# Transformer block: attention, pooling, gated merge and top-2 expert mixture

A Trainium2 kernel in Tile, and a series of changes to it. Each change is traced through the code, then its result is given.

The kernel normalises and modulates tokens and context, runs eight-head attention with a pooling branch, merges both through gates, and routes 256 tokens to two of 32 experts each. Weights stream from DRAM through the `ring` pools; the products with `w_in`, `w_attn`, `w_pool` and `w_out` split operands into `F32R` high and low parts and use three matmuls, `mm3`. TensorE accumulates in the PSUM tags `acc`, `two` and `tmp`, while Vector and Scalar evacuate it and, with GpSimd, normalise and build routing masks. The expert loop loads two experts ahead through `wtile`, gathers tokens with one-hot matrices and scatters results into `ya`; ranks beyond 64 are handled by `overflow` in a runtime branch. Tile derives all semaphores from tile accesses and gives each tile a slot at its first write.

## The inputs

The reference program's inputs, by name, type and shape:

~~~text
x: float32 [1, 256, 1024]
c: float32 [1, 1024]
ctx: float32 [1, 256, 1024]
c_ctx: float32 [1024]
ln_in_g: float32 [1024]
ln_in_b: float32 [1024]
w_mod: float32 [1, 1024, 6144]
b_mod: float32 [1, 6144]
w_in: float32 [1, 1024, 4096]
rpb: float32 [1, 8, 15, 31]
w_pool_grp: float32 [1, 4, 128, 128]
pool_scale: float32 [1, 512]
w_attn_proj: float32 [1, 512, 1024]
w_pool_proj: float32 [1, 512, 1024]
w_out: float32 [1, 1024, 1024]
ln1_g: float32 [1, 1024]
ln1_b: float32 [1, 1024]
w_router_group: float32 [1, 1024, 4]
b_router_group: float32 [1, 4]
w_router_expert: float32 [1, 1024, 32]
b_router_expert: float32 [1, 32]
w_expert_gate: float32 [1, 32, 1024, 512]
w_expert_up: float32 [1, 32, 1024, 512]
w_expert_down: float32 [1, 32, 512, 1024]
ln2_g: float32 [1, 1024]
ln2_b: float32 [1, 1024]
~~~

## The kernel

This version passes the check below.

~~~python
from contextlib import ExitStack
import concourse.bass as bass
import concourse.tile as tile
from concourse import mybir
from concourse.bass import ds
from concourse._compat import with_exitstack
F32 = mybir.dt.float32
F32R = mybir.dt.float32r
BF = mybir.dt.bfloat16
I32 = mybir.dt.int32
AF = mybir.ActivationFunctionType
OP = mybir.AluOpType
AX = mybir.AxisListType
PSUM = bass.MemoryType.PSUM
D = 1024
KD = 8
T = 256
H = 8
NE = 32
FE = 512
CAP = 64
OV = 25
EG = 2
ALPHA = 2.0 ** 0.25
EPS = 1e-5
NEG = -1e30
WINS = (2, 4, 8, 16)
PIECES = (slice(0, 512), slice(512, 768), slice(768, 1024))
@with_exitstack
def block_kernel(ctx, tc, x, cx, cols, rows, gate_bias, bands, w_mod, w_in, bias, w_grp, w_attn, w_pool, w_out,
                 w_rg, w_re, b_r, w_gate, w_up, w_down, out):
    nc = tc.nc
    P = 128
    keep = ctx.enter_context(tc.tile_pool(name="keep", bufs=1))
    longs = ExitStack()
    N = longs.enter_context(tc.tile_pool(name="N", bufs=1))
    ring = ctx.enter_context(tc.tile_pool(name="ring", bufs=8, side="right"))
    ps = ctx.enter_context(tc.tile_pool(name="ps", bufs=1, space=PSUM))
    V = nc.vector
    def acc(name):
        return ps.tile([P, 512], F32, tag="acc", bufs=4, name=name)
    def two(name):
        return ps.tile([P, 512], F32, tag="two", bufs=2, name=name)
    def tmpb(name):
        return ps.tile([P, 512], F32, tag="tmp", bufs=2, name=name)
    def big(shape, name):
        return ring.tile(shape, F32, tag="big", name=name)
    def split(hi, lo, src, low=None):
        nc.scalar.copy(hi, src)
        (low or V).tensor_sub(lo, src, hi.bitcast(F32))
    def mm3(o, ws, i0, ms, j0, start, stop):
        for n, (a, b) in enumerate(((0, 0), (0, 1), (1, 0))):
            nc.tensor.matmul(o, lhsT=ws[a][i0], rhs=ms[b][j0], start=start and n == 0, stop=stop and n == 2,
                             skip_group_check=True)
    def flat(t):
        return t.rearrange("p a b -> p (a b)")
    ALL = slice(None)
    colt = keep.tile([P, 84], F32, name="colt")
    nc.sync.dma_start(colt, cols)
    G_IN, B_IN, B_SH, B_SC, C_LAT, C_CTX, L1G, L1B, B_SH2, B_SC2, P_SC = range(0, 88, 8)
    ident = keep.tile([P, P], F32, name="ident")
    nc.gpsimd.memset(ident, 1.0)
    nc.gpsimd.affine_select(ident, ident, pattern=[[1, P]], compare_op=OP.is_equal, fill=0.0, base=0,
                            channel_multiplier=-1)
    epst = keep.tile([P, 1], F32, name="epst")
    nc.gpsimd.memset(epst, EPS)
    selc = N.tile([P, 2], F32, name="selc")
    nc.gpsimd.tensor_add(selc, ident[:, 0:2], ident[:, 32:34])
    nc.gpsimd.tensor_add(selc, selc, ident[:, 64:66])
    nc.gpsimd.tensor_add(selc, selc, ident[:, 96:98])
    ones = N.tile([P, P], F32, name="ones")
    nc.gpsimd.memset(ones, 1.0)
    onesb = N.tile([P, P], BF, name="onesb")
    nc.gpsimd.memset(onesb, 1.0)
    before = N.tile([P, P], BF, name="before")
    nc.gpsimd.affine_select(before, onesb, pattern=[[1, P]], compare_op=OP.is_gt, fill=0.0, base=0,
                            channel_multiplier=-1)
    iota = keep.tile([P, CAP], F32, name="iota")
    nc.gpsimd.iota(iota, pattern=[[1, CAP]], base=1, channel_multiplier=0, allow_small_or_imprecise_dtypes=True)
    zeros = N.tile([P, 256], F32, name="zeros")
    nc.gpsimd.memset(zeros, 0.0)
    rev = N.tile([P, NE], F32, name="rev")
    nc.gpsimd.iota(rev, pattern=[[-1, NE]], base=NE, channel_multiplier=0, allow_small_or_imprecise_dtypes=True)
    hrow = [N.tile([P, D], F32, name=f"hrow{i}") for i in range(2)]
    g2b = keep.tile([P, D], F32, name="g2b")
    sil = N.tile([P, KD, 32], F32, name="sil")
    kv = keep.tile([P, 8, 512], F32, tag="k16", name="kv")
    kT, vr = kv[:, 0:4, :], kv[:, 4:8, :]
    xbs = ExitStack()
    XB = xbs.enter_context(tc.tile_pool(name="XB", bufs=2))
    wss = ExitStack()
    W = wss.enter_context(tc.tile_pool(name="W", bufs=4))
    xas = ExitStack()
    XA = xas.enter_context(tc.tile_pool(name="XA", bufs=2))
    gts = ExitStack()
    G = gts.enter_context(tc.tile_pool(name="G", bufs=1))
    atts = ExitStack()
    Q = atts.enter_context(tc.tile_pool(name="Q", bufs=1))
    S1 = atts.enter_context(tc.tile_pool(name="S1", bufs=2))
    ctxs = ExitStack()
    C = ctxs.enter_context(tc.tile_pool(name="C", bufs=2))
    def x4(X, name, dt=F32):
        return X.tile([P, D], dt, tag="x4", bufs=2, name=name)
    def moments(src, name):
        st = keep.tile([P, 2, 6], F32, tag="st", bufs=2, name=name + "st")
        for i in range(2):
            V.bn_stats(st[:, i, :], src[i])
        mv = keep.tile([P, 4], F32, tag="mv", bufs=4, name=name + "mv")
        V.bn_aggr(mv[:, 0:2], flat(st))
        nc.scalar.activation(mv[:, 2:3], mv[:, 1:2], AF.Sqrt, bias=epst, scale=1.0)
        V.reciprocal(mv[:, 3:4], mv[:, 2:3])
        return mv
    def halves(t):
        return [t[:, 512 * j:512 * j + 512] for j in range(2)]
    V.memset(sil, 0.0)
    for j, c0 in enumerate((C_LAT, C_CTX)):
        with tc.high_priority():
            nc.scalar.activation(sil[:, :, j], colt[:, c0:c0 + 8], AF.Silu)
    mu4 = N.tile([P, 4], F32, name="mu4")
    with tc.high_priority():
        nc.scalar.activation(mu4[:, 0:1], epst, AF.Sqrt)
    w_in_k = w_in.rearrange("(k p) f -> p k f", p=P)
    w_mod_k = w_mod.rearrange("(k p) f -> p k f", p=P)
    wqs, wms = {}, {}
    def load_mod(k):
        wms[k] = big([P, KD, 2, P], f"wm{k}")
        for s in range(2):
            nc.sync.dma_start(wms[k][:, :, s, :], w_mod_k[:, :, D * s + P * k:D * s + P * k + P])
    def load_qk(k):
        if k % 2 == 0:
            wqs[k] = wqs[k + 1] = big([P, 2, D], f"wq{k}")
        nc.sync.dma_start(wqs[k][:, k % 2, :], w_in_k[:, k, 0:D])
    xn = []
    load_mod(0)
    for i in range(4):
        t = x4((XA, XB)[i // 2], f"xn{i}")
        nc.sync.dma_start(t, (x if i < 2 else cx)[P * (i % 2):P * (i % 2) + P, :])
        xn.append(t)
    load_qk(0)
    def normalise(i):
        mv = moments(halves(xn[i]), f"x{i}")
        if i % 2:
            V.tensor_scalar(xn[i], xn[i], mv[:, 0:1], mv[:, 3:4], op0=OP.subtract, op1=OP.mult)
        else:
            V.scalar_tensor_tensor(mv[:, 2:3], mv[:, 0:1], -1.0, mv[:, 3:4], op0=OP.mult, op1=OP.mult)
            nc.scalar.activation(xn[i], xn[i], AF.Identity, bias=mv[:, 2:3], scale=mv[:, 3:4])
    def wsplit(src, name, low=None):
        hi = W.tile([P, 512], F32R, tag="whi", name=name + "h")
        lo = W.tile([P, 512], F32R, tag="wlo", name=name + "l")
        split(hi, lo, src, low)
        return hi, lo
    hL = G.tile([P, 2, KD, 256], F32R, name="hL")
    hC = C.tile([P, 2, KD, 256], F32R, bufs=1, name="hC")
    hTs = [(t[:, 0], t[:, 1]) for t in (hL, hC)]
    qa = [two(f"qa{i}") for i in range(2)]
    ka = [acc(f"ka{i}") for i in range(4)]
    bst = Q.tile([P, H, 6, 64], F32, name="bst")
    qT = Q.tile([P, 4, 256], F32, name="qT")
    def modulation(k):
        if k:
            load_mod(k)
            load_qk(k)
        wm = wms[k]
        pm = tmpb(f"pm{k}")
        for j in range(KD):
            g = j % 4
            nc.tensor.matmul(pm[32 * g:32 * g + 32, 0:256], lhsT=sil[:, j, :], rhs=wm[:, j], start=j < 4,
                             stop=j >= 4)
        pms = C.tile([P, 2, P], F32, tag="pms", name=f"pms{k}")
        V.tensor_copy(flat(pms), pm[:, 0:256])
        for s in range(2):
            nc.tensor.matmul(pm[:, 256 + 2 * s:258 + 2 * s], lhsT=pms[:, s, :], rhs=selc, start=True, stop=True)
        mc = C.tile([P, 2, 2], F32, tag="mc", name=f"mc{k}")
        V.tensor_scalar(mc[:, 0], pm[:, 256:258], colt[:, B_SH + k:B_SH + k + 1], None, op0=OP.add)
        V.tensor_scalar(mc[:, 1], pm[:, 258:260], colt[:, B_SC + k:B_SC + k + 1], 1.0, op0=OP.add, op1=OP.add)
        sc = C.tile([P, 2, 2], F32, tag="sc", name=f"sc{k}")
        V.scalar_tensor_tensor(sc[:, 0], mc[:, 1], colt[:, B_IN + k:B_IN + k + 1], mc[:, 0], op0=OP.mult,
                               op1=OP.add)
        V.tensor_scalar(sc[:, 1], mc[:, 1], colt[:, G_IN + k:G_IN + k + 1], None, op0=OP.mult)
        return sc
    def modulate(k, sc, js):
        pt = tmpb(f"pt{k}{js[0]}")
        hm = C.tile([P, 512], F32, tag="hm", name=f"hm{k}{js[0]}")
        for i in range(2 * js[0], 2 * js[-1] + 2):
            nc.tensor.transpose(pt[:, P * i:P * i + P], xn[i][:, P * k:P * k + P], ident)
        for j in js:
            hs = slice(256 * j, 256 * j + 256)
            V.tensor_scalar(hm[:, hs], pt[:, hs], sc[:, 1, j:j + 1], sc[:, 0, j:j + 1], op0=OP.mult, op1=OP.add)
            split(hTs[j][0][:, k, :], hTs[j][1][:, k, :], hm[:, hs])
    def queries_keys(k):
        ws = wsplit(wqs[k][:, k % 2, 0:512], f"wqs{k}")
        for m in range(4):
            mm3(qa[m // 2][:, 256 * (m % 2):256 * (m % 2) + 256], ws, (ALL, slice(P * m, P * m + P)),
                hTs[0], (ALL, k), k == 0 and m % 2 == 0, k == 7)
        ws = wsplit(wqs[k][:, k % 2, 512:1024], f"wks{k}")
        for m in range(4):
            for j in range(2):
                mm3(ka[m][:, 256 * j:256 * j + 256], ws, (ALL, slice(P * m, P * m + P)), hTs[j], (ALL, k),
                    k == 0 and j == 0, k == 7)
    sc0 = modulation(0)
    for i in range(2):
        normalise(i)
    modulate(0, sc0, (0,))
    for i in range(2, 4):
        normalise(i)
    modulate(0, sc0, (1,))
    for k in range(KD):
        if k + 1 < KD:
            modulate(k + 1, modulation(k + 1), (0, 1))
        queries_keys(k)
    for i in range(2):
        nc.scalar.activation(flat(qT[:, 2 * i:2 * i + 2, :]), qa[i], AF.Copy, scale=0.125)
    for m in range(4):
        V.tensor_copy(kT[:, m, :], ka[m])
    nc.sync.dma_start(bst, bias)
    for r in range(2):
        b = bst[64 * r:64 * r + 64]
        v = b[:, :, :, 0:48].rearrange("p h j c -> p (h j) c")
        nc.gpsimd.affine_select(v, v, pattern=[[0, 48], [1, 48]], compare_op=OP.is_ge, fill=NEG, base=8,
                                channel_multiplier=-1)
        v = b[:, :, :, 16:64].rearrange("p h j c -> p (h j) c")
        nc.gpsimd.affine_select(v, v, pattern=[[0, 48], [-1, 48]], compare_op=OP.is_ge, fill=NEG, base=7 - 16,
                                channel_multiplier=1)
    gin, bin_ = (N.tile([P, D], F32, tag=f"bc{i}", name=f"gb{i}") for i in range(2))
    for i, t in enumerate((gin, bin_)):
        nc.sync.dma_start(t, rows[:, D * i:D * i + D].to_broadcast([P, D]))
    for i in range(2):
        nc.gpsimd.tensor_mul(hrow[i], xn[i], gin)
        nc.gpsimd.tensor_add(hrow[i], hrow[i], bin_)
    G2c = keep.tile([P, KD], F32, name="G2c")
    B2c = keep.tile([P, KD], F32, name="B2c")
    shc = N.tile([P, KD], F32, name="shc")
    scc = N.tile([P, KD], F32, name="scc")
    gbias = N.tile([P, 2, 256], F32, name="gbias")
    for j in range(4):
        nc.sync.dma_start(gbias[32 * j:32 * j + 1], gate_bias[j:j + 1])
    sums = []
    def mod_sum(n, E=V):
        wm = big([P, KD, 256], f"wr{n}")
        nc.sync.dma_start(wm, w_mod_k[:, :, 2048 + 256 * n:2304 + 256 * n])
        ms = N.tile([P, 256], F32, tag="ms", bufs=2, name=f"ms{n}")
        if E is V:
            V.tensor_scalar(ms, wm[:, 0, :], sil[:, 0, 0:1], None, op0=OP.mult)
            for k in range(1, KD):
                V.scalar_tensor_tensor(ms, wm[:, k, :], sil[:, k, 0:1], ms, op0=OP.mult, op1=OP.add)
        else:
            E.tensor_mul(wm, wm, sil[:, :, 0:1].to_broadcast([P, KD, 256]))
            for h in (4, 2):
                E.tensor_add(wm[:, 0:h], wm[:, 0:h], wm[:, h:2 * h])
            E.tensor_add(ms, wm[:, 0], wm[:, 1])
        if n // 4 in (0, 3):
            p = 32 * (n % 4)
            E.tensor_add(ms[p:p + 1], ms[p:p + 1], gbias[p:p + 1, n // 12])
        sums.append((n, ms))
    def mod_use():
        if not sums:
            return
        n, ms = sums.pop(0)
        if n // 4 in (0, 3):
            pb = tmpb(f"pb{n}")[:, 0:256]
            nc.tensor.matmul(pb, lhsT=ones, rhs=ms, start=True, stop=True)
            nc.scalar.copy((g2b if n // 4 else g1b)[:, 256 * (n % 4):256 * (n % 4) + 256], pb)
            return
        pb = tmpb(f"pb{n}")[:, 0:2]
        for kk in range(2):
            nc.tensor.matmul(pb[:, kk:kk + 1], lhsT=ms.rearrange("q (p kk) -> q kk p", kk=2)[:, kk, :],
                             rhs=ones[:, 0:1], start=True, stop=True)
        c = slice(2 * (n % 4), 2 * (n % 4) + 2)
        def cc(base):
            return colt[:, base + 2 * (n % 4):base + 2 * (n % 4) + 2]
        if n // 4 == 1:
            V.tensor_add(shc[:, c], pb, cc(B_SH2))
        else:
            V.tensor_add(scc[:, c], pb, cc(B_SC2))
            V.scalar_tensor_tensor(G2c[:, c], scc[:, c], 1.0, cc(L1G), op0=OP.add, op1=OP.mult)
            V.scalar_tensor_tensor(B2c[:, c], scc[:, c], 1.0, cc(L1B), op0=OP.add, op1=OP.mult)
            V.tensor_add(B2c[:, c], B2c[:, c], shc[:, c])
    def scores(n):
        tt, h = n // 8, n % 8
        hr = slice(64 * (h % 2), 64 * (h % 2) + 64)
        s = two(f"s{n}")
        nc.tensor.matmul(s, lhsT=qT[hr, h // 2, P * tt:P * tt + P], rhs=kT[hr, h // 2, :], start=True, stop=True)
        sb = S1.tile([P, 512], F32, tag="sb", bufs=4, name=f"sb{n}")
        mx = S1.tile([P, 8], F32, tag="mx", bufs=6, name=f"mx{n}")
        V.tensor_tensor_reduce(sb[:, 0:256], s[:, 0:256], flat(bst[:, h, 2 - 2 * tt:6 - 2 * tt, :]), 1.0,
                               -3.0e38, OP.add, OP.max, mx[:, 0:1])
        V.tensor_tensor_reduce(sb[:, 256:512], s[:, 256:512], zeros, 1.0, mx[:, 0:1], OP.add, OP.max, mx[:, 1:2])
        V.tensor_scalar(mx[:, 2:3], mx[:, 1:2], -1.0, None, op0=OP.mult)
        nc.scalar.activation(sb, sb, AF.Exp, bias=mx[:, 2:3], scale=1.0, accum_out=mx[:, 3:4])
        V.reciprocal(mx[:, 4:5], mx[:, 3:4])
        V.tensor_scalar(sb, sb, mx[:, 4:5], None, op0=OP.mult)
        sbs[n] = sb
    def turn_p(n):
        sb = sbs.pop(n)
        pt = tmpb(f"ptt{n}")
        for j in range(4):
            nc.tensor.transpose(pt[:, P * j:P * j + P], sb[:, P * j:P * j + P], ident)
        t = S.tile([P, 4, P], F32, tag="pT", bufs=4, name=f"pT{n}")
        nc.scalar.copy(flat(t), pt)
        pTs[n] = t
    sbs, done = {}, [3]
    for n in range(done[0]):
        scores(n)
    g1b = N.tile([P, D], F32, tag="bc0", name="g1b")
    va = [acc(f"va{i}") for i in range(4)]
    for k in range(KD):
        if k % 4 == 0:
            wv = big([P, 4, 512], f"wv{k}")
            nc.sync.dma_start(wv, w_in_k[:, k:k + 4, 1024:1536])
        mod_use()
        if k % 2 == 1:
            mod_sum(k // 2)
        ws = wsplit(wv[:, k % 4, :], f"wvs{k}")
        for i in range(4):
            mm3(va[i], hTs[i // 2], (ALL, k, slice(P * (i % 2), P * (i % 2) + P)), ws, (ALL, ALL), k == 0, k == 7)
    mod_use()
    for i in range(4):
        nc.scalar.copy(vr[:, i, :], va[i])
    ctxs.close()
    scrs = ExitStack()
    S = scrs.enter_context(tc.tile_pool(name="S", bufs=2))
    yaT = [x4(XA, f"yaT{i}", F32R).rearrange("p (k t) -> p k t", k=4) for i in range(2)]
    pTs = {}
    for i in range(16):
        for n in range(done[0], min(i + 3, 16)):
            scores(n)
        done[0] = max(done[0], min(i + 3, 16))
        turn_p(i)
        if i % 2 == 0:
            continue
        tt, m = i // 8, i % 8 // 2
        ts = slice(P * tt, P * tt + P)
        if m == 0:
            mod_use()
        if m == 1:
            mod_sum(4 + tt, nc.gpsimd)
        po = tmpb(f"po{tt}{m}")
        for j in range(4):
            for r in range(2):
                nc.tensor.matmul(po[64 * r:64 * r + 64, 0:P],
                                 lhsT=vr[:, j, 128 * m + 64 * r:128 * m + 64 * r + 64], rhs=pTs[i - 1 + r][:, j, :],
                                 start=j == 0, stop=j == 3)
        split(yaT[0][:, m, ts], yaT[1][:, m, ts], po[:, 0:P])
    scrs.close()
    atts.close()
    B = gts.enter_context(tc.tile_pool(name="B", bufs=1))
    ring2 = ctx.enter_context(tc.tile_pool(name="ring2", bufs=4, side="right"))
    wpa = keep.tile([P, 4, D], F32, tag="k16", name="wpa")
    band = big([P, 4, 2, 256], "band")
    nc.sync.dma_start(band, bands)
    ur = B.tile([P, 2, 512], F32, name="ur")
    ua = [two(f"ua{i}") for i in range(2)]
    for k in range(KD):
        if k % 4 == 0:
            wu = big([P, 4, 512], f"wu{k}")
            nc.sync.dma_start(wu, w_in_k[:, k:k + 4, 1536:2048])
        mod_use()
        if k in (1, 4):
            mod_sum(6 + k // 4)
        ws = wsplit(wu[:, k % 4, :], f"wus{k}")
        for i in range(2):
            mm3(ua[i], hTs[0], (ALL, k, slice(P * i, P * i + P)), ws, (ALL, ALL), k == 0, k == 7)
    for i in range(2):
        nc.scalar.copy(ur[:, i, :], ua[i])
    wgt = B.tile([P, 4, P], F32, name="wgt")
    nc.sync.dma_start(wgt, w_grp.rearrange("g i o -> i g o"))
    ypT = [x4(XB, f"ypT{i}", F32R).rearrange("p (k t) -> p k t", k=4) for i in range(2)]
    for g in range(4):
        pp = tmpb(f"pp{g}")
        for i in range(2):
            nc.tensor.matmul(pp[:, 0:256], lhsT=ur[:, i, P * g:P * g + P], rhs=band[:, g, i, :], start=i == 0,
                             stop=i == 1)
        pd = B.tile([P, 256], F32, tag="pd", bufs=2, name=f"pd{g}")
        nc.scalar.copy(pd, pp[:, 0:256])
        pq = tmpb(f"pq{g}")
        nc.tensor.matmul(pq[:, 0:256], lhsT=wgt[:, g, :], rhs=pd, start=True, stop=True)
        py = B.tile([P, 256], F32, tag="pd", bufs=2, name=f"py{g}")
        nc.scalar.activation(py, pq[:, 0:256], AF.Copy, scale=colt[:, P_SC + g:P_SC + g + 1])
        split(ypT[0][:, g, :], ypT[1][:, g, :], py)
    sg = [ring2.tile([P, KD, 256], F32, tag="big2", name=f"sg{b}") for b in range(2)]
    for b in range(2):
        ga = [acc(f"ga{b}{i}") for i in range(4)]
        for k in range(KD):
            if k % 2 == 0:
                wg = big([P, 2, D], f"wg{b}{k}")
                nc.sync.dma_start(wg, w_in_k[:, k:k + 2, 2048 + D * b:2048 + D * b + D])
            for j in range(2):
                ws = wsplit(wg[:, k % 2, 512 * j:512 * j + 512], f"wgs{b}{k}{j}", nc.gpsimd if j > b else V)
                for m in range(4):
                    mm3(ga[2 * j + m // 2][:, 256 * (m % 2):256 * (m % 2) + 256], ws,
                        (ALL, slice(P * m, P * m + P)), hTs[0], (ALL, k), k == 0 and m % 2 == 0, k == 7)
            mod_use()
            if k in ((0, 2, 4, 6), (2, 5))[b]:
                mod_sum(8 + k // 2 if b == 0 else 12 + k // 4)
        for i in range(4):
            nc.scalar.activation(flat(sg[b][:, 2 * i:2 * i + 2, :]), ga[i], AF.Sigmoid)
    gts.close()
    ring3 = ctx.enter_context(tc.tile_pool(name="ring3", bufs=3, side="right"))
    for b, w in enumerate((w_attn, w_pool)):
        wk = w.rearrange("(k p) f -> p k f", p=P)
        pj = [acc(f"pj{b}{i}") for i in range(4)]
        for k in range(4):
            if k % 2 == 0:
                wp = big([P, 2, D], f"wp{b}{k}") if b else wpa[:, k:k + 2, :]
                nc.sync.dma_start(wp, wk[:, k:k + 2, :])
            for j in range(2):
                ws = wsplit(wp[:, k % 2, 512 * j:512 * j + 512], f"wps{b}{k}{j}")
                for m in range(4):
                    mm3(pj[2 * j + m // 2][:, 256 * (m % 2):256 * (m % 2) + 256], ws,
                        (ALL, slice(P * m, P * m + P)), (yaT, ypT)[b], (ALL, k),
                        k == 0 and m % 2 == 0, k == 3)
            mod_use()
            if k == 1:
                mod_sum(14 + b)
        if b == 0:
            xas.close()
            ring5 = ctx.enter_context(tc.tile_pool(name="ring5", bufs=1, side="right"))
        if b == 1:
            mT = keep.tile([P, 2, KD, 256], F32R, tag="k16", name="mT")
        for i in range(4):
            s = flat(sg[b][:, 2 * i:2 * i + 2, :])
            V.tensor_mul(s, pj[i], s)
            if b == 1:
                o = flat(sg[0][:, 2 * i:2 * i + 2, :])
                nc.gpsimd.tensor_add(o, o, s)
                split(flat(mT[:, 0, 2 * i:2 * i + 2, :]), flat(mT[:, 1, 2 * i:2 * i + 2, :]), o)
    rw = N.tile([P, D], F32, tag="bc1", name="rw")
    wr, GW, BW = (rw[:, 288 * i:288 * i + 288].rearrange("p (k e) -> p k e", k=KD) for i in range(3))
    wr4 = wr.rearrange("p (a b) e -> p a b e", a=4)
    for w, e in ((w_rg, slice(0, 4)), (w_re, slice(4, 36))):
        for a in range(4):
            nc.sync.dma_start(wr4[:, a, :, e], w.rearrange("(a p b) e -> a p b e", a=4, b=2)[a])
    V.tensor_mul(GW, wr, G2c.unsqueeze(2).to_broadcast([P, KD, 36]))
    V.tensor_mul(BW, wr, B2c.unsqueeze(2).to_broadcast([P, KD, 36]))
    gb = N.tile([P, 72], F32, name="gb")
    for i, t in enumerate((GW, BW)):
        V.tensor_reduce(gb[:, 36 * i:36 * i + 36], t.rearrange("p k e -> p e k"), axis=AX.X, op=OP.add)
    brow = N.tile([1, 36], F32, name="brow")
    nc.sync.dma_start(brow, b_r)
    V.tensor_add(gb[0:1, 36:72], gb[0:1, 36:72], brow)
    pgb = tmpb("pgb")[:, 0:72]
    nc.tensor.matmul(pgb, lhsT=ones, rhs=gb, start=True, stop=True)
    gbs = N.tile([P, 72], F32, name="gbs")
    V.tensor_copy(gbs, pgb)
    w_out_k = w_out.rearrange("(k p) f -> p k f", p=P)
    pls = [two(f"pl{i}") for i in range(2)]
    rT = [x4(XB, f"rT{j}").rearrange("p (k t) -> p k t", k=4) for j in range(2)]
    mT2 = (mT[:, 0], mT[:, 1])
    rst = [N.tile([P, 2, 6], F32, name=f"rst{i}") for i in range(2)]
    def logits(j, i):
        for k in range(4):
            nc.tensor.matmul(pls[i][:, 0:36], lhsT=rT[j][:, k, P * i:P * i + P], rhs=GW[:, 4 * j + k, :],
                             start=j == 0 and k == 0, stop=j == 1 and k == 3)
    for j in range(2):
        cs = slice(512 * j, 512 * j + 512)
        oa = [acc(f"oa{i}{j}") for i in range(2)]
        todo = []
        for k in range(KD):
            if k % 4 == 0:
                wo = big([P, 4, 512], f"wo{j}{k}")
                nc.sync.dma_start(wo, w_out_k[:, k:k + 4, cs])
            nc.gpsimd.tensor_mul(wo[:, k % 4, :], wo[:, k % 4, :], g1b[:, cs])
            ws = wsplit(wo[:, k % 4, :], f"wos{j}{k}")
            if k < 4:
                for i in range(2):
                    mm3(oa[i], mT2, (ALL, k, slice(P * i, P * i + P)), ws, (ALL, ALL), k == 0, False)
            else:
                todo.append((k, ws))
        for i in range(2):
            ts = slice(P * i, P * i + P)
            for k, ws in todo:
                mm3(oa[i], mT2, (ALL, k, ts), ws, (ALL, ALL), False, k == 7)
            h = hrow[i][:, cs]
            V.scalar_tensor_tensor(h, h, ALPHA, oa[i], op0=OP.mult, op1=OP.add)
            V.bn_stats(rst[i][:, j, :], h)
            pt = tmpb(f"pth{i}{j}")
            hv = h.rearrange("p (a q b) -> p a b q", a=2, b=2)
            for k in range(4):
                nc.tensor.transpose(pt[:, P * k:P * k + P], hv[:, k // 2, k % 2, :], ident)
            nc.scalar.copy(rT[j][:, :, ts], pt.rearrange("p (a b) -> p a b", a=4))
        if j == 0:
            for i in range(2):
                logits(0, i)
    wss.close()
    ring4 = ctx.enter_context(tc.tile_pool(name="ring4", bufs=2, side="right"))
    mvs = []
    for i in range(2):
        logits(1, i)
    xbs.close()
    ring6 = ctx.enter_context(tc.tile_pool(name="ring6", bufs=1, side="right"))
    lg = N.tile([P, 2, 36], F32, name="lg")
    hx = keep.tile([P, 2, 2, KD, P], F32R, tag="k16", name="hx")
    for i in range(2):
        mv = N.tile([P, 5], F32, name=f"rmv{i}")
        V.bn_aggr(mv[:, 0:2], flat(rst[i]))
        nc.scalar.activation(mv[:, 2:3], mv[:, 1:2], AF.Sqrt, bias=epst, scale=1.0)
        V.reciprocal(mv[:, 3:4], mv[:, 2:3])
        V.tensor_scalar(mv[:, 4:5], mv[:, 3:4], -1.0, None, op0=OP.mult)
        mvs.append(mv)
    for i in range(2):
        V.scalar_tensor_tensor(lg[:, i, :], gbs[:, 0:36], mvs[i][:, 0:1], pls[i][:, 0:36], op0=OP.mult, op1=OP.subtract)
        V.scalar_tensor_tensor(lg[:, i, :], lg[:, i, :], mvs[i][:, 4:5], gbs[:, 36:72], op0=OP.mult, op1=OP.add)
    for i in range(2):
        hv = [hx[:, a, i].rearrange("p (a b) q -> p a b q", a=4) for a in range(2)]
        z = N.tile([P, D], F32, tag=f"bc{i}", name=f"z{i}")
        V.tensor_tensor(mvs[i][:, 2:3], mvs[i][:, 0:1], mvs[i][:, 4:5], op=OP.mult)
        for o, v in ((hv[0], hrow[i].rearrange("p (a q b) -> p a b q", a=4, b=2)), (z, hrow[i])):
            nc.scalar.activation(o, v, AF.Identity, bias=mvs[i][:, 2:3], scale=mvs[i][:, 3:4])
        nc.gpsimd.tensor_sub(hv[1], z.rearrange("p (a q b) -> p a b q", a=4, b=2), hv[0].bitcast(F32))
    def rt(shape, name):
        return N.tile(shape, F32, name=name)
    def kt(shape, name):
        return keep.tile(shape, F32, name=name)
    def bc(a, n):
        return a.unsqueeze(2).to_broadcast([P, 2, n])
    def ttr(o, a, b, op, m):
        V.tensor_tensor_reduce(o, a, b, 1.0, -3.0e38, op, OP.max, m)
    warm = two("warm")
    for _ in range(4):
        nc.tensor.matmul(warm[0:36], lhsT=lg[:, 1, :], rhs=hrow[1][:, 0:512], start=True, stop=True)
    gm = rt([P, 2], "gm")
    V.tensor_reduce(gm, lg[:, :, 0:4], axis=AX.X, op=OP.max)
    g4 = rt([P, 2, 4], "g4")
    gx = rt([P, 2], "gx")
    V.tensor_tensor(g4, lg[:, :, 0:4], bc(gm, 4), op=OP.is_equal)
    for i in range(2):
        ttr(g4[:, i], g4[:, i], rev[:, NE - 4:NE], OP.mult, gx[:, i:i + 1])
    for i in range(2):
        V.tensor_scalar(g4[:, i], g4[:, i], gx[:, i:i + 1], -3.0e38, op0=OP.not_equal, op1=OP.mult)
    se = [rt([P, 2, NE], f"se{j}") for j in range(2)]
    mm = rt([P, 2, 2], "mm")
    for i in range(2):
        ttr(se[0][:, i].rearrange("p (g e) -> p g e", g=4), lg[:, i, 4:36].rearrange("p (g e) -> p g e", g=4),
            g4[:, i, :].unsqueeze(2).to_broadcast([P, 4, 8]), OP.add, mm[:, i, 0:1])
    eq = [rt([P, 2, NE], f"eq{j}") for j in range(2)]
    oh = [kt([P, 2, NE], f"oh{j}") for j in range(2)]
    ox = rt([P, 2, 2], "ox")
    asg = N.tile([P, 2, NE], BF, name="asg")
    for j in range(2):
        V.tensor_tensor(eq[j], se[j], bc(mm[:, :, j], NE), op=OP.is_equal)
        for i in range(2):
            ttr(eq[j][:, i], eq[j][:, i], rev, OP.mult, ox[:, i, j:j + 1])
        for i in range(2):
            if j == 0:
                V.tensor_scalar(oh[0][:, i], eq[0][:, i], ox[:, i, 0:1], -3.0e38, op0=OP.is_equal, op1=OP.mult)
            else:
                V.scalar_tensor_tensor(asg[:, i], eq[1][:, i], ox[:, i, 1:2], oh[0][:, i], op0=OP.is_equal,
                                       op1=OP.add)
        if j == 0:
            for i in range(2):
                ttr(se[1][:, i], se[0][:, i], oh[0][:, i], OP.add, mm[:, i, 1:2])
            for i in range(2):
                V.tensor_scalar(oh[0][:, i], eq[0][:, i], ox[:, i, 0:1], None, op0=OP.is_equal)
    for i in range(2):
        V.tensor_scalar(oh[1][:, i], eq[1][:, i], ox[:, i, 1:2], None, op0=OP.is_equal)
    E = nc.gpsimd
    ge = kt([P, 2, 4], "ge")
    E.tensor_sub(ge, lg[:, :, 0:4], bc(gm, 4))
    nc.scalar.activation(ge, ge, AF.Exp)
    gs = kt([P, 2, 2], "gs")
    E.tensor_add(gs, ge[:, :, 0:2], ge[:, :, 2:4])
    E.tensor_add(gs[:, :, 0], gs[:, :, 0], gs[:, :, 1])
    ee = kt([P, 2], "ee")
    E.tensor_sub(ee, mm[:, :, 1], mm[:, :, 0])
    nc.scalar.activation(ee, ee, AF.Exp)
    dn = kt([P, 2], "dn")
    E.tensor_mul(dn, ee, gs[:, :, 0])
    E.tensor_add(dn, dn, gs[:, :, 0])
    pw = kt([P, 2, 2], "pw")
    V.reciprocal(pw[:, :, 0], dn)
    E.tensor_mul(pw[:, :, 1], pw[:, :, 0], ee)
    comb = keep.tile([P, 2, NE], F32, name="comb")
    E.tensor_mul(comb, oh[0], bc(pw[:, :, 0], NE))
    E.tensor_mul(oh[1], oh[1], bc(pw[:, :, 1], NE))
    E.tensor_add(comb, comb, oh[1])
    pos = keep.tile([P, 2, NE], F32, name="pos")
    for i in range(2):
        pl = tmpb(f"pc_{i}")
        if i == 1:
            nc.tensor.matmul(pl[:, 0:NE], lhsT=onesb, rhs=asg[:, 0, :], start=True, stop=False)
        nc.tensor.matmul(pl[:, 0:NE], lhsT=before, rhs=asg[:, i, :], start=i == 0, stop=True)
        V.scalar_tensor_tensor(pos[:, i, :], pl[:, 0:NE], 1.0, asg[:, i, :], op0=OP.add, op1=OP.mult)
    pl = tmpb("pcnt")
    for i in range(2):
        nc.tensor.matmul(pl[:, 0:NE], lhsT=onesb, rhs=asg[:, i, :], start=i == 0, stop=i == 1)
    cnt = keep.tile([P, 1], I32, name="cnt")
    V.tensor_reduce(cnt, pl[:, 0:NE], axis=AX.X, op=OP.max)
    longs.close()
    M = ctx.enter_context(tc.tile_pool(name="M", bufs=2))
    ring7 = ctx.enter_context(tc.tile_pool(name="ring7", bufs=1, side="right"))
    def dispatch(n, posv, combv, io, tag):
        w = n * CAP
        OH = keep.tile([P, 2, EG * CAP], F32R, tag="OH", name="OH" + tag)[:, :, 0:w]
        OG = M.tile([P, 2, w], F32, tag="OG", name="OG" + tag)
        for i in range(2):
            o = OH[:, i, :].rearrange("p (e s) -> p e s", e=n)
            V.tensor_tensor(o, io.unsqueeze(1).to_broadcast([P, n, CAP]),
                            posv[:, i, :].unsqueeze(2).to_broadcast([P, n, CAP]), op=OP.is_equal)
        for i in range(2):
            o = OH[:, i, :].rearrange("p (e s) -> p e s", e=n)
            V.tensor_tensor(OG[:, i, :].rearrange("p (e s) -> p e s", e=n), o.bitcast(F32),
                            combv[:, i, :].unsqueeze(2).to_broadcast([P, n, CAP]), op=OP.mult)
        xg = M.tile([P, KD, w], F32, tag="xg", name="xg" + tag)
        def step(k2):
            pd = tmpb("pd" + tag + str(k2))
            for kk in range(2):
                k = 2 * k2 + kk
                for a in range(4):
                    nc.tensor.matmul(pd[:, w * kk:w * kk + w], lhsT=hx[:, a % 2, a // 2, k, :],
                                     rhs=OH[:, a // 2, :], start=a == 0, stop=a == 3)
                src = pd[:, w * kk:w * kk + w]
                if kk:
                    nc.scalar.activation(xg[:, k, :], src, AF.Identity, bias=B2c[:, k:k + 1], scale=G2c[:, k:k + 1])
                else:
                    V.tensor_scalar(xg[:, k, :], src, G2c[:, k:k + 1], B2c[:, k:k + 1], op0=OP.mult, op1=OP.add)
        return xg, OG, step
    def gate_up(xg, c0, wgu, tag, mid=None):
        gu = two("gu" + tag).rearrange("p (a b) -> p a b", a=2)
        for k in range(KD):
            if mid:
                mid(k)
            w = wgu(k)
            for f in range(2):
                nc.tensor.matmul(gu[64 * f:64 * f + 64], lhsT=xg[:, k, c0:c0 + CAP],
                                 rhs=w[:, :, 256 * f:256 * f + 256], start=k == 0, stop=k == 7)
        si = M.tile([P, 256], F32, tag="si", bufs=1, name="si" + tag)
        nc.scalar.activation(si, gu[:, 0, :], AF.Silu)
        V.tensor_mul(si, gu[:, 1, :], si)
        return si
    def turn(si, tag):
        pt = tmpb("pat" + tag)
        for m in range(2):
            nc.tensor.transpose(pt[:, P * m:P * m + P], si[:, P * m:P * m + P], ident)
        aT = M.tile([P, 2, 2, CAP], F32, tag="aT", bufs=2, name="aT" + tag)
        nc.scalar.copy(aT.rearrange("p a b c -> p (a b c)"), pt[:, 0:256])
        return aT
    def down(aT, wd, ypt, par, tag):
        y = tmpb("y" + tag)
        for f in range(4):
            w = wd(f)
            for d in range(2):
                nc.tensor.matmul(y[64 * d:64 * d + 64], lhsT=aT[:, f % 2, f // 2, :],
                                 rhs=w[:, 512 * d:512 * d + 512], start=f == 0, stop=f == 3)
        yp = ypt()
        for d in range(2):
            V.tensor_mul(yp[64 * par:64 * par + 64, 512 * d:512 * d + 512], y[64 * d:64 * d + 64],
                         g2b[64 * d:64 * d + 64, 512 * d:512 * d + 512])
        return yp
    def spread_back(OG, c0, n, tag):
        po = tmpb("pot" + tag)
        for i in range(2):
            nc.tensor.transpose(po[0:n, P * i:P * i + P], OG[:, i, c0:c0 + n], ident)
        OT = M.tile([P, 256], F32, tag="OT", bufs=1, name="OT" + tag)
        V.tensor_copy(OT[0:n], po[0:n, 0:256])
        return OT
    r1, r2, r3, r4 = (ring, "big"), (ring2, "big2"), (ring3, "big3"), (ring4, "big4")
    order = [r2] * 2 + [r3] * 3 + [r1] * 4 + [r2] * 2 + [r1] * 4 + [r4] * 2 + [(ring6, "big6"), (ring7, "big7")]
    order.insert(5, (ring5, "big5"))
    slot = [0]
    def wtile(shape, name):
        r, t = order[slot[0] % 20]
        slot[0] += 1
        return r.tile(shape, F32, tag=t, name=name)
    def load_gate_up(e):
        ts = []
        for q in range(4):
            t = wtile([P, 2, 2, 512], f"wgu{e}_{q}")
            for s, w in enumerate((w_gate, w_up)):
                nc.sync.dma_start(t[:, s], w[e].rearrange("(a p b) f -> a p b f", a=4, b=2)[q])
            ts.append(t)
        return lambda k: ts[k // 2][:, :, k % 2, :]
    def load_down(e):
        ts = []
        for q in range(2):
            t = wtile([P, 2, D], f"wd{e}_{q}")
            wk = w_down[e].rearrange("(k p) f -> p k f", p=P)
            for c in PIECES if e == NE - 1 and q == 1 else (ALL,):
                nc.sync.dma_start(t[:, :, c], wk[:, 2 * q:2 * q + 2, c])
            ts.append(t)
        return lambda f: ts[f // 2][:, f % 2, :]
    ya = [[acc(f"ya{i}{d}") for d in range(2)] for i in range(2)]
    def group(e0, n):
        es = slice(e0, e0 + n)
        return dispatch(n, pos[:, :, es], comb[:, :, es], iota, f"d{e0}")
    def overflow():
        with tc.For_i(0, NE, 1) as ev:
            pe = M.tile([P, 2, 2], F32, tag="pe", bufs=1, name="pe")
            V.tensor_copy(pe[:, 0, :].unsqueeze(2), pos[:, :, ds(ev, 1)])
            V.tensor_copy(pe[:, 1, :].unsqueeze(2), comb[:, :, ds(ev, 1)])
            def wgu(k):
                t = M.tile([P, 2, 512], F32, tag="yp", bufs=1, name=f"owg{k}")
                for s, w in enumerate((w_gate, w_up)):
                    nc.gpsimd.dma_start(t[:, s:s + 1, :],
                                      w[ds(ev, 1)].rearrange("o (a p b) f -> p (o a) b f", a=4, b=2)[:, k // 2, k % 2:k % 2 + 1, :])
                return t
            def wd(f):
                t = M.tile([P, 1, D], F32, tag="yp", bufs=1, name=f"owd{f}")
                nc.gpsimd.dma_start(t, w_down[ds(ev, 1)].rearrange("o (k p) f -> p (o k) f", p=P)[:, f:f + 1, :])
                return t[:, 0, :]
            for b in range(1, T // CAP):
                io = M.tile([P, CAP], F32, tag="io", bufs=1, name=f"io{b}")
                V.tensor_scalar(io, iota, float(CAP * b), None, op0=OP.add)
                xg, OG, step = dispatch(1, pe[:, 0, :].unsqueeze(2), pe[:, 1, :].unsqueeze(2), io, f"o{b}")
                si = gate_up(xg, 0, wgu, f"o{b}", lambda k: k % 2 or step(k // 2))
                yp = down(turn(si, f"o{b}"), wd, lambda: M.tile([P, D], F32, tag="yp", bufs=1, name=f"ypo{b}"), 0, f"o{b}")
                OT = spread_back(OG, 0, CAP, f"o{b}")
                for i in range(2):
                    for d in range(2):
                        cs = slice(512 * d, 512 * d + 512)
                        po = tmpb(f"po{b}{i}{d}")
                        nc.tensor.matmul(po, lhsT=OT[0:CAP, P * i:P * i + P], rhs=yp[0:CAP, cs], start=True,
                                         stop=True)
                        V.tensor_add(res[:, i, cs], res[:, i, cs], po)
    def two_rows(i, name):
        r, t = wtile([P, 2, D], name + "r"), wtile([P, 2, D], name)
        nc.sync.dma_start(r[0:1], rows[:, D * i:D * i + 2 * D])
        for j in range(2):
            for d in range(2):
                c = slice(512 * d, 512 * d + 512)
                nc.gpsimd.partition_broadcast(t[:, j, c], r[0:1, j, c])
        return t
    def first_residual():
        r = wtile([P, 2, D], "res")
        l1 = two_rows(2, "l1")
        for i in range(2):
            o = r[:, i]
            a, b = (hx[:, j, i].rearrange("p (a b) q -> p a b q", a=4).bitcast(F32) for j in range(2))
            V.tensor_add(o.rearrange("p (a q b) -> p a b q", a=4, b=2), a, b)
            V.scalar_tensor_tensor(o, o, ALPHA, l1[:, 0], op0=OP.mult, op1=OP.mult)
            V.scalar_tensor_tensor(o, l1[:, 1], ALPHA, o, op0=OP.mult, op1=OP.add)
        return r
    loaded, groups, acts, outs = {}, {}, {}, {}
    def load_ahead(e):
        if e < NE - 2:
            loaded[e] = (load_gate_up(e), load_down(e))
        elif e == NE - 2:
            gus = [load_gate_up(i) for i in (e, e + 1)]
            for i in range(2):
                loaded[e + i] = (gus[i], load_down(e + i))
    def finish(e):
        if e % 2 == 0:
            OG = groups[e // 2][1]
            outs[e // 2] = (spread_back(OG, 0, 2 * CAP, f"e{e}"), M.tile([P, D], F32, tag="yp", bufs=1, name=f"yp{e}"))
        OT, yp = outs[e // 2]
        down(acts.pop(e), loaded.pop(e)[1], lambda: yp, e % 2, f"e{e}")
        if e % 2 == 1:
            for i in range(2):
                for d in range(2):
                    nc.tensor.matmul(ya[i][d], lhsT=OT[:, P * i:P * i + P], rhs=yp[:, 512 * d:512 * d + 512],
                                     start=e == 1, stop=e == NE - 1)
    load_ahead(0)
    load_ahead(1)
    groups[0] = group(0, EG)
    acts_in = {}
    def ahead(g):
        if g not in groups:
            groups[g] = group(EG * g, EG)
            for k2 in range(4):
                groups[g][2](k2)
    for e in range(NE):
        if e == OV - 1:
            res = first_residual()
        load_ahead(e + 2)
        if e == NE - 4:
            l2 = two_rows(4, "l2")
        def mid(k):
            if e == 0 and k % 2 == 0:
                groups[0][2](k // 2)
            if e - 1 in acts_in and k == 1:
                acts[e - 1] = turn(acts_in.pop(e - 1), f"e{e - 1}")
            if e - 1 in acts and k == 2 and e != NE - 1:
                finish(e - 1)
        if e % 2 == 0 and e:
            ahead(e // 2)
        acts_in[e] = gate_up(groups[e // 2][0], CAP * (e % 2), loaded[e][0], f"e{e}", mid)
        if e in (0, OV):
            acts[e] = turn(acts_in.pop(e), f"e{e}")
            finish(e)
        if e % 2 == 1 and e != OV and e + 1 < NE:
            ahead(e // 2 + 1)
        if e == OV:
            most = nc.values_load(cnt[0:1, 0:1], min_val=0, max_val=T)
            with tc.If(most > CAP):
                overflow()
        if e == OV + 1:
            for i in range(2):
                for d in range(2):
                    nc.tensor.matmul(ya[i][d], lhsT=ident, rhs=res[:, i, 512 * d:512 * d + 512], start=False,
                                     stop=False)
    finish(NE - 2)
    aT = turn(acts_in.pop(NE - 1), f"e{NE - 1}")
    wd = loaded.pop(NE - 1)[1]
    OT, yp = outs[NE // 2 - 1]
    ys = [t(f"yl{n}") for n, t in enumerate((two, two, tmpb))]
    def piece(n, fs):
        c, y = PIECES[n], ys[n]
        w = (c.stop - c.start) // 2
        for f in fs:
            for d in range(2):
                nc.tensor.matmul(y[64 * d:64 * d + 64, 0:w], lhsT=aT[:, f % 2, f // 2, :],
                                 rhs=wd(f)[:, c.start + w * d:c.start + w * d + w], start=f == 0, stop=f == 3)
        if fs[-1] == 3:
            for d in range(2):
                o = slice(c.start + w * d, c.start + w * d + w)
                V.tensor_mul(yp[64:128, o], y[64 * d:64 * d + 64, 0:w], g2b[64 * d:64 * d + 64, o])
    def gather(n):
        c = PIECES[n]
        for i in range(2):
            nc.tensor.matmul(ya[i][c.start // 512][:, c.start % 512:c.start % 512 + c.stop - c.start],
                             lhsT=OT[:, P * i:P * i + P], rhs=yp[:, c], start=False, stop=n != 1)
    for n in range(3):
        piece(n, (0, 1))
    for n in range(3):
        piece(n, (2, 3))
        gather(n)
    l2g, l2b = l2[:, 0], l2[:, 1]
    fin = keep.tile([P, 2, D], F32, tag="k16", name="fin")
    mvs = []
    for i in range(2):
        st = M.tile([P, 4, 6], F32, name=f"fst{i}", bufs=1)
        for j in range(4):
            V.bn_stats(st[:, j, :], ya[i][j // 2][:, 256 * (j % 2):256 * (j % 2) + 256])
        mv = M.tile([P, 5], F32, name=f"fmv{i}", bufs=1)
        V.bn_aggr(mv[:, 0:2], flat(st))
        nc.scalar.activation(mv[:, 2:3], mv[:, 1:2], AF.Sqrt, bias=epst, scale=1.0)
        V.reciprocal(mv[:, 3:4], mv[:, 2:3])
        mvs.append(mv)
    for d in range(2):
        for i in range(2):
            cs = slice(512 * d, 512 * d + 512)
            V.scalar_tensor_tensor(fin[:, i, cs], ya[i][d], mvs[i][:, 0:1], l2g[:, cs], op0=OP.subtract, op1=OP.mult)
    for d in range(2):
        for i in (1, 0):
            cs = slice(512 * d, 512 * d + 512)
            f = fin[:, i, cs]
            if i == 0:
                nc.scalar.activation(f, f, AF.Copy, scale=mvs[i][:, 3:4])
                nc.gpsimd.tensor_add(f, f, l2b[:, cs])
            else:
                V.scalar_tensor_tensor(f, f, mvs[i][:, 3:4], l2b[:, cs], op0=OP.mult, op1=OP.add)
            nc.sync.dma_start(out[P * i:P * i + P, cs], f)
def kernel(**inputs):
    import numpy as np
    import concourse.bacc as bacc
    from concourse.bass_utils import run_bass_kernel_spmd as run
    a = {k: np.asarray(v) for k, v in inputs.items()}
    def col(v):
        return np.asarray(v).reshape(-1, 128).T
    def pair(v):
        return np.asarray(v).reshape(4, 128, 2).transpose(1, 0, 2).reshape(128, 8)
    b_mod = a["b_mod"][0]
    arrays = {}
    arrays["x"] = a["x"][0]
    arrays["ctx"] = a["ctx"][0]
    arrays["cols"] = np.concatenate(
        [col(a["ln_in_g"]), col(a["ln_in_b"]), col(b_mod[0:1024]), col(b_mod[1024:2048]), col(a["c"][0]),
         col(a["c_ctx"]), pair(a["ln1_g"][0]), pair(a["ln1_b"][0]), pair(b_mod[3072:4096]), pair(b_mod[4096:5120]),
         col(a["pool_scale"][0])], axis=1)
    arrays["rows"] = np.concatenate(
        [a["ln_in_g"], a["ln_in_b"], a["ln1_g"][0], a["ln1_b"][0], a["ln2_g"][0], a["ln2_b"][0]])[None]
    arrays["gate_bias"] = np.stack([b_mod[2048:3072].reshape(4, 256), b_mod[5120:6144].reshape(4, 256)], axis=1)
    s, t = np.arange(256)[:, None], np.arange(256)[None, :]
    bands = []
    for w in WINS:
        lo, hi = np.maximum(t - w // 2, 0), np.minimum(t + w // 2, 256)
        bands.append(((s >= lo) & (s < hi)) / np.float32(hi - lo) - (s == t))
    arrays["bands"] = np.stack(bands).astype(np.float32).reshape(4, 2, 128, 256).transpose(2, 0, 1, 3)
    arrays["w_mod"] = a["w_mod"][0]
    arrays["w_in"] = a["w_in"][0]
    qc = np.arange(64)
    col_off = np.clip(qc[None, :] - qc[:, None], -15, 15) + 15
    row_off = np.arange(6)[None, :] + 5 - np.arange(2)[:, None]
    rpb = a["rpb"][0]
    bias = rpb[:, row_off[:, :, None, None], col_off[None, None]]
    arrays["bias"] = bias.transpose(1, 3, 0, 2, 4).reshape(128, 8, 6, 64)
    for n in ("w_pool_grp", "w_attn_proj", "w_pool_proj", "w_out", "w_router_group", "w_router_expert"):
        arrays[n] = a[n][0]
    arrays["b_r"] = np.concatenate([a["b_router_group"][0], a["b_router_expert"][0]])[None]
    for n in ("w_expert_gate", "w_expert_up", "w_expert_down"):
        arrays[n] = a[n][0]
    nc = bacc.Bacc("TRN2", target_bir_lowering=False, num_devices=1)
    feed, args = {}, []
    for n, v in arrays.items():
        v = np.ascontiguousarray(v)
        feed[f"in_{n}_dram"] = v
        args.append(nc.dram_tensor(f"in_{n}_dram", v.shape, mybir.dt.from_np(v.dtype), kind="ExternalInput").ap())
    args.append(nc.dram_tensor("out_0_dram", (T, D), F32, kind="ExternalOutput").ap())
    with tile.TileContext(nc) as tc:
        block_kernel(tc, *args)
    r = run(nc, [feed], core_ids=[0])
    return r.results[0]["out_0_dram"].reshape(1, T, D)
~~~

## The check

Each version is built for the chip and then run in the instruction-level simulator with its race detector on. The run must end, and the outputs must be finite and agree with the reference within bounds. A version can fail by a data race (a PSUM bank conflict among them), a semaphore race, a deadlock, NaN or inf, wrong values, a read of memory that it has not written, or a refusal by the build. The simulator fills memory that was never written with NaN and refuses most reads of bytes that still belong to an earlier tile. Tile gives a tile its slot at its first write; tiles of one tag take their slots in the order in which the code first writes them, while other ready work may be reordered; a deadlock over slots is found when the kernel is built.

## Change 1, to the kernel above

~~~diff
--- before.py
+++ after.py
@@ -76,7 +76,7 @@
     nc.gpsimd.affine_select(before, onesb, pattern=[[1, P]], compare_op=OP.is_gt, fill=0.0, base=0,
                             channel_multiplier=-1)
     iota = keep.tile([P, CAP], F32, name="iota")
-    nc.gpsimd.iota(iota, pattern=[[1, CAP]], base=1, channel_multiplier=0, allow_small_or_imprecise_dtypes=True)
+    nc.gpsimd.iota(iota, pattern=[[1, CAP]], base=0, channel_multiplier=0, allow_small_or_imprecise_dtypes=True)
     zeros = N.tile([P, 256], F32, name="zeros")
     nc.gpsimd.memset(zeros, 0.0)
     rev = N.tile([P, NE], F32, name="rev")
@@ -443,14 +443,15 @@
     gbs = N.tile([P, 72], F32, name="gbs")
     V.tensor_copy(gbs, pgb)
     w_out_k = w_out.rearrange("(k p) f -> p k f", p=P)
-    pls = [two(f"pl{i}") for i in range(2)]
+    pl = two("pl")
     rT = [x4(XB, f"rT{j}").rearrange("p (k t) -> p k t", k=4) for j in range(2)]
+    lgT = N.tile([36, 256], F32, name="lgT")
     mT2 = (mT[:, 0], mT[:, 1])
     rst = [N.tile([P, 2, 6], F32, name=f"rst{i}") for i in range(2)]
-    def logits(j, i):
+    def logits(j, ts, k0):
         for k in range(4):
-            nc.tensor.matmul(pls[i][:, 0:36], lhsT=rT[j][:, k, P * i:P * i + P], rhs=GW[:, 4 * j + k, :],
-                             start=j == 0 and k == 0, stop=j == 1 and k == 3)
+            nc.tensor.matmul(pl[0:36, ts], lhsT=GW[:, 4 * j + k, :], rhs=rT[j][:, k, ts], start=j == 0 and k == 0,
+                             stop=j == 1 and k == 3, skip_group_check=True)
     for j in range(2):
         cs = slice(512 * j, 512 * j + 512)
         oa = [acc(f"oa{i}{j}") for i in range(2)]
@@ -479,13 +480,12 @@
                 nc.tensor.transpose(pt[:, P * k:P * k + P], hv[:, k // 2, k % 2, :], ident)
             nc.scalar.copy(rT[j][:, :, ts], pt.rearrange("p (a b) -> p a b", a=4))
         if j == 0:
-            for i in range(2):
-                logits(0, i)
+            logits(0, slice(0, 256), 0)
     wss.close()
     ring4 = ctx.enter_context(tc.tile_pool(name="ring4", bufs=2, side="right"))
     mvs = []
     for i in range(2):
-        logits(1, i)
+        logits(1, slice(P * i, P * i + P), 4)
     xbs.close()
     ring6 = ctx.enter_context(tc.tile_pool(name="ring6", bufs=1, side="right"))
     lg = N.tile([P, 2, 36], F32, name="lg")
@@ -498,26 +498,24 @@
         V.tensor_scalar(mv[:, 4:5], mv[:, 3:4], -1.0, None, op0=OP.mult)
         mvs.append(mv)
     for i in range(2):
-        V.scalar_tensor_tensor(lg[:, i, :], gbs[:, 0:36], mvs[i][:, 0:1], pls[i][:, 0:36], op0=OP.mult, op1=OP.subtract)
+        ts = slice(P * i, P * i + P)
+        nc.scalar.copy(lgT[:, ts], pl[0:36, ts])
+        pq = tmpb(f"pq_{i}")[:, 0:36]
+        nc.tensor.transpose(pq, lgT[:, ts], ident[0:36, 0:36])
+        V.scalar_tensor_tensor(lg[:, i, :], gbs[:, 0:36], mvs[i][:, 0:1], pq, op0=OP.mult, op1=OP.subtract)
         V.scalar_tensor_tensor(lg[:, i, :], lg[:, i, :], mvs[i][:, 4:5], gbs[:, 36:72], op0=OP.mult, op1=OP.add)
     for i in range(2):
+        V.tensor_scalar(hrow[i], hrow[i], mvs[i][:, 0:1], mvs[i][:, 3:4], op0=OP.subtract, op1=OP.mult)
+        zv = hrow[i].rearrange("p (a q b) -> p a b q", a=4, b=2)
         hv = [hx[:, a, i].rearrange("p (a b) q -> p a b q", a=4) for a in range(2)]
-        z = N.tile([P, D], F32, tag=f"bc{i}", name=f"z{i}")
-        V.tensor_tensor(mvs[i][:, 2:3], mvs[i][:, 0:1], mvs[i][:, 4:5], op=OP.mult)
-        for o, v in ((hv[0], hrow[i].rearrange("p (a q b) -> p a b q", a=4, b=2)), (z, hrow[i])):
-            nc.scalar.activation(o, v, AF.Identity, bias=mvs[i][:, 2:3], scale=mvs[i][:, 3:4])
-        nc.gpsimd.tensor_sub(hv[1], z.rearrange("p (a q b) -> p a b q", a=4, b=2), hv[0].bitcast(F32))
+        nc.scalar.copy(hv[0], zv)
+        nc.gpsimd.tensor_sub(hv[1], zv, hv[0].bitcast(F32))
     def rt(shape, name):
         return N.tile(shape, F32, name=name)
-    def kt(shape, name):
-        return keep.tile(shape, F32, name=name)
     def bc(a, n):
         return a.unsqueeze(2).to_broadcast([P, 2, n])
     def ttr(o, a, b, op, m):
         V.tensor_tensor_reduce(o, a, b, 1.0, -3.0e38, op, OP.max, m)
-    warm = two("warm")
-    for _ in range(4):
-        nc.tensor.matmul(warm[0:36], lhsT=lg[:, 1, :], rhs=hrow[1][:, 0:512], start=True, stop=True)
     gm = rt([P, 2], "gm")
     V.tensor_reduce(gm, lg[:, :, 0:4], axis=AX.X, op=OP.max)
     g4 = rt([P, 2, 4], "g4")
@@ -533,7 +531,7 @@
         ttr(se[0][:, i].rearrange("p (g e) -> p g e", g=4), lg[:, i, 4:36].rearrange("p (g e) -> p g e", g=4),
             g4[:, i, :].unsqueeze(2).to_broadcast([P, 4, 8]), OP.add, mm[:, i, 0:1])
     eq = [rt([P, 2, NE], f"eq{j}") for j in range(2)]
-    oh = [kt([P, 2, NE], f"oh{j}") for j in range(2)]
+    oh = [rt([P, 2, NE], f"oh{j}") for j in range(2)]
     ox = rt([P, 2, 2], "ox")
     asg = N.tile([P, 2, NE], BF, name="asg")
     for j in range(2):
@@ -554,19 +552,19 @@
     for i in range(2):
         V.tensor_scalar(oh[1][:, i], eq[1][:, i], ox[:, i, 1:2], None, op0=OP.is_equal)
     E = nc.gpsimd
-    ge = kt([P, 2, 4], "ge")
+    ge = rt([P, 2, 4], "ge")
     E.tensor_sub(ge, lg[:, :, 0:4], bc(gm, 4))
     nc.scalar.activation(ge, ge, AF.Exp)
-    gs = kt([P, 2, 2], "gs")
+    gs = rt([P, 2, 2], "gs")
     E.tensor_add(gs, ge[:, :, 0:2], ge[:, :, 2:4])
     E.tensor_add(gs[:, :, 0], gs[:, :, 0], gs[:, :, 1])
-    ee = kt([P, 2], "ee")
+    ee = rt([P, 2], "ee")
     E.tensor_sub(ee, mm[:, :, 1], mm[:, :, 0])
     nc.scalar.activation(ee, ee, AF.Exp)
-    dn = kt([P, 2], "dn")
+    dn = rt([P, 2], "dn")
     E.tensor_mul(dn, ee, gs[:, :, 0])
     E.tensor_add(dn, dn, gs[:, :, 0])
-    pw = kt([P, 2, 2], "pw")
+    pw = rt([P, 2, 2], "pw")
     V.reciprocal(pw[:, :, 0], dn)
     E.tensor_mul(pw[:, :, 1], pw[:, :, 0], ee)
     comb = keep.tile([P, 2, NE], F32, name="comb")
@@ -580,6 +578,7 @@
             nc.tensor.matmul(pl[:, 0:NE], lhsT=onesb, rhs=asg[:, 0, :], start=True, stop=False)
         nc.tensor.matmul(pl[:, 0:NE], lhsT=before, rhs=asg[:, i, :], start=i == 0, stop=True)
         V.scalar_tensor_tensor(pos[:, i, :], pl[:, 0:NE], 1.0, asg[:, i, :], op0=OP.add, op1=OP.mult)
+        V.tensor_scalar(pos[:, i, :], pos[:, i, :], -1.0, None, op0=OP.add)
     pl = tmpb("pcnt")
     for i in range(2):
         nc.tensor.matmul(pl[:, 0:NE], lhsT=onesb, rhs=asg[:, i, :], start=i == 0, stop=i == 1)
@@ -590,7 +589,7 @@
     ring7 = ctx.enter_context(tc.tile_pool(name="ring7", bufs=1, side="right"))
     def dispatch(n, posv, combv, io, tag):
         w = n * CAP
-        OH = keep.tile([P, 2, EG * CAP], F32R, tag="OH", name="OH" + tag)[:, :, 0:w]
+        OH = M.tile([P, 2, w], F32R, tag="OH", bufs=1, name="OH" + tag)
         OG = M.tile([P, 2, w], F32, tag="OG", name="OG" + tag)
         for i in range(2):
             o = OH[:, i, :].rearrange("p (e s) -> p e s", e=n)
~~~

The change numbers slots from zero, accumulates the router logits transposed in one `pl` tile, normalises `hrow` in place, drops `warm` and moves small tiles and `OH` to other pools. Two things are to be checked: whether `pos` and `iota` agree for assigned, unassigned and overflow tokens, and whether the one starting matmul in `logits` covers every column of `pl` that later matmuls accumulate on.

`before` is 1 where the column exceeds the partition, so its matmul counts earlier tokens; for i == 1 the `onesb` matmul adds the first 128. An assigned token gets (rank + 1) · 1 − 1 = rank, counted from 0, and an unassigned one gets −1. `iota` is 0 to 63, so ranks 0 to 63 match one slot each and −1 matches none. In `overflow`, `io` adds 64, 128 and 192, which covers ranks 64 to 255.

`logits(0, slice(0, 256), 0)` starts at k == 0 on `pl[0:36, 0:256]`. By the Trainium skill's page "PSUM — Partial Sum Buffer", that matmul clears the bank's bits in the quadrants it writes and sets them on its columns. The other three, and the eight on columns 0–127 and 128–255, do not start and add onto set bits. The transposes return `pq` as [128, 36].

`hrow[i]` is overwritten after its transposes and `bn_stats`. The tiles moved to `N` are last read before `longs.close()`. `OH` still has one slot, read by the `step` matmuls.

Verdict: it passes the check.

Result: the version passed the check.

## Change 2, on top of change 1

~~~diff
--- before.py
+++ after.py
@@ -76,7 +76,7 @@
     nc.gpsimd.affine_select(before, onesb, pattern=[[1, P]], compare_op=OP.is_gt, fill=0.0, base=0,
                             channel_multiplier=-1)
     iota = keep.tile([P, CAP], F32, name="iota")
-    nc.gpsimd.iota(iota, pattern=[[1, CAP]], base=0, channel_multiplier=0, allow_small_or_imprecise_dtypes=True)
+    nc.gpsimd.iota(iota, pattern=[[1, CAP]], base=1, channel_multiplier=0, allow_small_or_imprecise_dtypes=True)
     zeros = N.tile([P, 256], F32, name="zeros")
     nc.gpsimd.memset(zeros, 0.0)
     rev = N.tile([P, NE], F32, name="rev")
@@ -689,12 +689,12 @@
             def wgu(k):
                 t = M.tile([P, 2, 512], F32, tag="yp", bufs=1, name=f"owg{k}")
                 for s, w in enumerate((w_gate, w_up)):
-                    nc.gpsimd.dma_start(t[:, s:s + 1, :],
+                    nc.sync.dma_start(t[:, s:s + 1, :],
                                       w[ds(ev, 1)].rearrange("o (a p b) f -> p (o a) b f", a=4, b=2)[:, k // 2, k % 2:k % 2 + 1, :])
                 return t
             def wd(f):
                 t = M.tile([P, 1, D], F32, tag="yp", bufs=1, name=f"owd{f}")
-                nc.gpsimd.dma_start(t, w_down[ds(ev, 1)].rearrange("o (k p) f -> p (o k) f", p=P)[:, f:f + 1, :])
+                nc.sync.dma_start(t, w_down[ds(ev, 1)].rearrange("o (k p) f -> p (o k) f", p=P)[:, f:f + 1, :])
                 return t[:, 0, :]
             for b in range(1, T // CAP):
                 io = M.tile([P, CAP], F32, tag="io", bufs=1, name=f"io{b}")
~~~

The change sets the base of `iota` to 1 and issues the weight loads in `overflow` from `nc.sync` instead of `nc.gpsimd`. Two things are to be checked: whether the loads indexed by `ev` can run on the sync queue with each `yp` tile ordered against its readers, and whether `iota` and `pos` count slots from the same origin in `dispatch`.

`load_gate_up` and `load_down` already bring `w_gate`, `w_up` and `w_down` into `F32` tiles from `nc.sync`, so these loads need no cast. `ev` runs 0 to 31 in `tc.For_i(0, NE, 1)`, whose back edge is a barrier over all engines, so sync makes every trip. The weight tiles share `tag="yp", bufs=1`: each is first written after the matmuls that read the previous tile, whichever queue issues the load. The first place holds.

In the version it starts from, `pos` ends with `V.tensor_scalar(pos[:, i, :], pos[:, i, :], -1.0, None, op0=OP.add)`, so ranks count from 0 and unassigned tokens hold −1. `iota` is now 1 to 64. `dispatch` fills `OH` by `OP.is_equal` between the two: ranks 1 to 64 land in slots 0 to 63, and rank 0 equals no entry. `overflow` adds 64, 128 and 192, so its entries begin at 65.

Each expert's first token therefore has a zero row in that expert's columns of `OH` and of `OG`, which is `OH` times `comb`. Token 0 has rank 0 at both its experts and loses its whole expert sum. Those rows of `out` are finite and wrong.

Verdict: it gives wrong values.

Result: the version gave wrong values.

~~~text
output 0 (1, 256, 1024): relative error 3.456e-01 (under 2e-2 is asked for); farthest at (0, 13, 566): 8.499210357666016 for -78.38685607910156
~~~

## Change 3, on top of change 1

~~~diff
--- before.py
+++ after.py
@@ -689,12 +689,12 @@
             def wgu(k):
                 t = M.tile([P, 2, 512], F32, tag="yp", bufs=1, name=f"owg{k}")
                 for s, w in enumerate((w_gate, w_up)):
-                    nc.gpsimd.dma_start(t[:, s:s + 1, :],
+                    nc.sync.dma_start(t[:, s:s + 1, :],
                                       w[ds(ev, 1)].rearrange("o (a p b) f -> p (o a) b f", a=4, b=2)[:, k // 2, k % 2:k % 2 + 1, :])
                 return t
             def wd(f):
                 t = M.tile([P, 1, D], F32, tag="yp", bufs=1, name=f"owd{f}")
-                nc.gpsimd.dma_start(t, w_down[ds(ev, 1)].rearrange("o (k p) f -> p (o k) f", p=P)[:, f:f + 1, :])
+                nc.sync.dma_start(t, w_down[ds(ev, 1)].rearrange("o (k p) f -> p (o k) f", p=P)[:, f:f + 1, :])
                 return t[:, 0, :]
             for b in range(1, T // CAP):
                 io = M.tile([P, CAP], F32, tag="io", bufs=1, name=f"io{b}")
~~~

The change issues the expert weight loads inside `overflow`, in `wgu` and `wd`, from `nc.sync` instead of `nc.gpsimd`. Two things are to be checked: whether the sync engine can address `w_gate`, `w_up` and `w_down` through `ev` within the loop and the `tc.If`, and whether each load into the single `yp` slot stays ordered after the previous tile's readers and behind earlier sync loads without a deadlock.

`ev` comes from `tc.For_i(0, NE, 1)`, so `w[ds(ev, 1)]` stays within experts 0 to 31. The loop's back edge is a barrier over all engines, so sync makes every trip. Each load is a plain copy into 128 partitions of `F32`, from tensors that `load_gate_up` and `load_down` already read through `nc.sync`. The Trainium skill's page "DMA: Bandwidth & Descriptors" assigns plain copies to the hardware queues of SP and ACT. Sync can issue them.

At e == OV, `finish(e)` runs before `overflow()`, so the `ya` matmuls have read the pair's `yp` tile. Inside, each `owg`, `owd` and `ypo` tile takes the one slot after its predecessor's matmuls, and none of those matmuls needs a later `yp` tile.

The last sync loads before `tc.If` are `load_ahead(27)`. After three tiles for `first_residual`, these are `wtile` calls 165 to 170, counted from 0: entries 5 to 10 of `order`. Their slots come from five tiles of expert 24 and the first of expert 25, read by `gate_up(24)`, `finish(24)` and `gate_up(25)`, all ahead of the branch. Nothing there waits for `overflow`.

Verdict: it passes the check.

Result: the version passed the check.

## Change 4, to the kernel above

~~~diff
--- before.py
+++ after.py
@@ -367,9 +367,9 @@
     ypT = [x4(XB, f"ypT{i}", F32R).rearrange("p (k t) -> p k t", k=4) for i in range(2)]
     for g in range(4):
         pp = tmpb(f"pp{g}")
-        for i in range(2):
-            nc.tensor.matmul(pp[:, 0:256], lhsT=ur[:, i, P * g:P * g + P], rhs=band[:, g, i, :], start=i == 0,
-                             stop=i == 1)
+        for i, t0, t1 in ((0, 0, 136), (1, 136, 256), (1, 120, 136)):
+            nc.tensor.matmul(pp[:, t0:t1], lhsT=ur[:, i, P * g:P * g + P], rhs=band[:, g, i, t0:t1],
+                             start=i == 0, stop=i == 1, skip_group_check=True)
         pd = B.tile([P, 256], F32, tag="pd", bufs=2, name=f"pd{g}")
         nc.scalar.copy(pd, pp[:, 0:256])
         pq = tmpb(f"pq{g}")
@@ -516,7 +516,7 @@
     def ttr(o, a, b, op, m):
         V.tensor_tensor_reduce(o, a, b, 1.0, -3.0e38, op, OP.max, m)
     warm = two("warm")
-    for _ in range(4):
+    for _ in range(3):
         nc.tensor.matmul(warm[0:36], lhsT=lg[:, 1, :], rhs=hrow[1][:, 0:512], start=True, stop=True)
     gm = rt([P, 2], "gm")
     V.tensor_reduce(gm, lg[:, :, 0:4], axis=AX.X, op=OP.max)
~~~

The change splits the pooling matmuls into `pp` into three column ranges, omitting parts of `band`, and runs three `warm` matmuls instead of four. Two things are to be checked: whether every omitted part of `band` is zero for all of `WINS`, and whether the written-bits in `pp` make columns 136 to 256 overwrite and columns 120 to 136 accumulate.

The widest of `WINS` is 16, so column t has nonzero rows s from t − 8 to t + 7, and the diagonal term lies inside. Half i = 0 holds rows 0 to 127: t − 8 ≤ 127 gives t ≤ 135, and its matmul covers columns 0 to 135. Half i = 1 holds rows 128 to 255: t + 7 ≥ 128 gives t ≥ 121, and its two matmuls cover 120 to 255. Every omitted entry is zero, for narrower windows too.

The first matmul has `start=i == 0` true and writes all 128 partitions. The Trainium skill's page "PSUM — Partial Sum Buffer" says such a matmul clears the bits of the whole 2 KiB bank and sets those of its own columns, 0 to 135. The second finds 136 to 255 clear and overwrites; the third finds 120 to 135 set and adds. Tile keeps accesses to one bank of one tile in the order of the code, for two matmuls as queue order only, so this order stands, and `nc.scalar.copy(pd, pp[:, 0:256])` reads only written columns.

The `warm` matmuls are identical, and no line reads `warm`.

Verdict: it passes the check.

Result: the version passed the check.
